# A change to a kernel

A Trainium2 kernel in Tile. Each change is traced through the code before it is run; then its result is given, and at the end why.

## The inputs

From the reference program:

~~~python
D_MODEL = 1024
BATCH = 1
SEQ = 1024
DEPTH = 1
NSA_HEADS = 8
NSA_KV_GROUPS = 2
NSA_HEAD_DIM = 64
CMP_BLOCK = 32
CMP_STRIDE = 16
CMP_HIDDEN = 128
SEL_BLOCK = 64
SEL_TOPK = 8
WINDOW = 512
Q_BLOCK = 128
GLA_HEADS = 4
GLA_DK = 64
GLA_DV = 128
GLA_CHUNK = 64
GLA_LOWRANK = 16
GLA_TAU = 16.0
D_FF = 2816
EPS = 1e-6
NEG_INF = -1e30
FORCE = 1e9
NSA_Q_W = NSA_HEADS * NSA_HEAD_DIM
NSA_KV_W = NSA_KV_GROUPS * NSA_HEAD_DIM
GLA_K_W = GLA_HEADS * GLA_DK
GLA_V_W = GLA_HEADS * GLA_DV
D_MIX = NSA_Q_W + GLA_V_W
IN_SPLITS = (NSA_Q_W, NSA_KV_W, NSA_KV_W, NSA_KV_W, NSA_KV_W, NSA_KV_W, NSA_KV_W, NSA_HEADS * 3, GLA_K_W, GLA_K_W, GLA_V_W, GLA_V_W, GLA_LOWRANK)
D_IN_PROJ = sum(IN_SPLITS)
kernel_name = 'nsa_gla_macaron_hybrid'
_drawn_inputs = setup_inputs
def setup_inputs(seed: int = 0) -> dict:
    key = jax.random.key(seed)
    ks = jax.random.split(key, 24)
    f32 = jnp.float32
    def nrm(k, shape, scale):
        return jax.random.normal(k, shape, f32) * scale
    def gain(k, n):
        return 1.0 + 0.02 * jax.random.normal(k, (DEPTH, n), f32)
    L = DEPTH
    return {
        'x': nrm(ks[0], (BATCH, SEQ, D_MODEL), 1.0),
        'ffn1_norm': gain(ks[1], D_MODEL),
        'ffn1_w_gate': nrm(ks[2], (L, D_MODEL, D_FF), D_MODEL ** -0.5),
        'ffn1_w_up': nrm(ks[3], (L, D_MODEL, D_FF), D_MODEL ** -0.5),
        'ffn1_w_down': nrm(ks[4], (L, D_FF, D_MODEL), D_FF ** -0.5),
        'mix_norm': gain(ks[5], D_MODEL),
        'w_in': nrm(ks[6], (L, D_MODEL, D_IN_PROJ), D_MODEL ** -0.5),
        'nsa_pe_k': nrm(ks[7], (L, CMP_BLOCK, NSA_HEAD_DIM), 0.02),
        'nsa_w1_k': nrm(ks[8], (L, CMP_BLOCK * NSA_HEAD_DIM, CMP_HIDDEN), (CMP_BLOCK * NSA_HEAD_DIM) ** -0.5),
        'nsa_w2_k': nrm(ks[9], (L, CMP_HIDDEN, NSA_HEAD_DIM), CMP_HIDDEN ** -0.5),
        'nsa_pe_v': nrm(ks[10], (L, CMP_BLOCK, NSA_HEAD_DIM), 0.02),
        'nsa_w1_v': nrm(ks[11], (L, CMP_BLOCK * NSA_HEAD_DIM, CMP_HIDDEN), (CMP_BLOCK * NSA_HEAD_DIM) ** -0.5),
        'nsa_w2_v': nrm(ks[12], (L, CMP_HIDDEN, NSA_HEAD_DIM), CMP_HIDDEN ** -0.5),
        'gla_w_a2': nrm(ks[13], (L, GLA_LOWRANK, GLA_K_W), GLA_LOWRANK ** -0.5),
        'gla_b_a': nrm(ks[14], (L, GLA_K_W), 0.1),
        'gla_norm': gain(ks[15], GLA_DV),
        'w_out': nrm(ks[16], (L, D_MIX, D_MODEL), D_MIX ** -0.5),
        'ffn2_norm': gain(ks[17], D_MODEL),
        'ffn2_w_gate': nrm(ks[18], (L, D_MODEL, D_FF), D_MODEL ** -0.5),
        'ffn2_w_up': nrm(ks[19], (L, D_MODEL, D_FF), D_MODEL ** -0.5),
        'ffn2_w_down': nrm(ks[20], (L, D_FF, D_MODEL), D_FF ** -0.5),
        'final_norm': 1.0 + 0.02 * jax.random.normal(ks[21], (D_MODEL,), f32),
    }
def setup_inputs(seed=0):
    import zlib
    import numpy as np
    out = dict(_drawn_inputs(seed))
    spreads = {}
    factors = {'ffn1_norm': 5.148,
     'mix_norm': 3.223,
     'nsa_pe_k': 200.0,
     'nsa_pe_v': 200.0,
     'gla_b_a': 3.404,
     'gla_norm': 21.069,
     'ffn2_norm': 29.276,
     'final_norm': 20.714}
    for name, (base, spread) in spreads.items():
        noise = np.random.default_rng([zlib.crc32(name.encode()), seed]).standard_normal(out[name].shape)
        drawn = base * np.exp(spread * noise) if base else spread * noise
        out[name] = __import__('jax').numpy.asarray(drawn.astype(out[name].dtype))
    for name, factor in factors.items():
        out[name] = (out[name] * factor).astype(out[name].dtype)
    return out
~~~

## The kernel

This version passes the check below. Parts that the changes do not touch are left out, as marked.

~~~python
from contextlib import ExitStack
import concourse.bass as bass
import concourse.tile as tile
from concourse import mybir
F32 = mybir.dt.float32
R32 = mybir.dt.float32r
BF = mybir.dt.bfloat16
I32 = mybir.dt.int32
AF = mybir.ActivationFunctionType
OP = mybir.AluOpType
AX = mybir.AxisListType
PSUM = bass.MemoryType.PSUM
D = 1024
T = 1024
KT = 8
FT = 22
# ... lines 17 to 21 left out
SCR = (3, 0)
# ... lines 23 to 30 left out
class Layer:
# ... lines 32 to 42 left out
        self.idle = []
        self.small = pool("small", 2)
        self.nt = pool("nt", 2)
        self.raw = pool("raw", 3)
        self.ps = pool("ps", 1, space=PSUM)
        self.pp = None
        self.dram = pool("dram", 1, space=bass.MemoryType.DRAM)
# ... lines 50 to 52 left out
        self.hold, self.late, self.begun = None, False, None
        self.side, self.owed, self.turn = [], 0, False
        ctx.enter_context(tc.manual_schedule())
    def tick(self, n=1):
        for _ in range(n):
            if not self.late:
                self.settle()
            if self.owed and (self.turn or not self.side):
                self.owed -= 1
                self.fetch()
                self.turn = False
            elif self.side:
                self.turn = True
                try:
                    next(self.side[0])
                except StopIteration:
                    self.side.pop(0)
                if self.late:
                    self.settle()
# ... lines 72 to 80 left out
        if any(w is self.wtile[i] for w, _ in self.wrest):
            self.settle()
        return self.wtile[i]
    def warm(self, bank, n):
        for _ in range(n):
            self.nc.tensor.matmul(bank, self.blank, self.blank[:, None].to_broadcast([128, 4, 128]), start=True, stop=True,
                                  skip_group_check=True)
# ... lines 88 to 111 left out
    def room(self, kinds):
        return sum(s[1] in kinds for s in self.vacant)
    def take(self, kinds, name, dt=R32, shape=(128, 2, 512)):
        for k in kinds:
            for s in self.vacant:
                if s[1] == k:
                    self.vacant.remove(s)
                    t = s[0].tile(list(shape), dt, name=name, tag="s")
                    self.home[id(t)] = t, s
                    return t
        raise ValueError(f"no slot for {name}")
    def free(self, *tiles):
        for t in tiles:
            self.vacant.append(self.home.pop(id(t))[1])
# ... lines 126 to 146 left out
    def one_bank(self, i):
        return (self.ps if i < 4 else self.pp[1]).tile([128, 512], F32, name="bank", tag=f"b{i}")
# ... lines 149 to 154 left out
    def mm3(self, ps, w, x, first, last):
        mm = self.nc.tensor.matmul
        mm(ps, w[0], x[0], start=first, stop=False, skip_group_check=True)
        mm(ps, w[0], x[1], start=False, stop=False, skip_group_check=True)
        mm(ps, w[1], x[0], start=False, stop=last, skip_group_check=True)
# ... lines 160 to 162 left out
    def raws(self, i, n=3):
        for j in range(i, min(i + n, len(self.wsrc))):
            if j not in self.wraw:
                self.wraw[j] = self.raw.tile([128, 1024], F32, name="raw", tag="raw")
                self.nc.sync.dma_start(self.wraw[j], self.wsrc[j])
    def fetch(self, n=1):
        for _ in range(n):
# ... lines 170 to 183 left out
    def settle(self):
        for w, raw in self.wrest:
# ... lines 186 to 191 left out
    def squares(self, st, x, ts, k, eng, first="acc"):
# ... lines 193 to 203 left out
        if len(st["sums"]) > 2:
            acc, prev, _ = st["sums"]
# ... lines 206 to 211 left out
    def rms(self, st, bank=3, gap=1):
        nc = self.nc
        sums = st["sums"]
# ... lines 215 to 220 left out
        for _ in range(gap):
            yield
        v = self.small.tile([128, 4], F32, name="v")[:, :nt]
        nc.vector.tensor_scalar(v, ss, 1.0 / D, EPS, op0=OP.mult, op1=OP.add)
# ... lines 225 to 228 left out
        st["rb"] = (self.one_bank(bank) if isinstance(bank, int) else bank[1])[:, :nt * 128]
        for tt in range(nt):
            nc.tensor.matmul(st["rb"][:, tt * 128:tt * 128 + 128], r[:, tt:tt + 1].to_broadcast([128, 128]),
                             self.ident, start=(tt == 0), stop=(tt == nt - 1), skip_group_check=True)
        yield
    def norm(self, st, x, h, which, half, bank=3, inplace=False, wait=0, pace=1, gap=1):
        yield
        if len(st["sums"]) > 1:
            self.total(st, self.nc.vector)
        for _ in range(1 + wait):
            yield
        yield from self.rms(st, bank, gap)
        yield from self.normed(st["rb"], x, h, which, half, inplace, pace)
    def normed(self, rb, x, h, which, half, inplace=False, pace=1):
        nc = self.nc
        ts = slice(half * 512, half * 512 + 512)
        lows = []
        for k in range(KT + 2):
            if k > 1:
                lows.pop(0)()
            if k < KT:
# ... lines 250 to 256 stand in the diff
        self.nc.scalar.activation(t[:, 0], src, AF.Copy)
        return lambda: self.nc.vector.tensor_tensor(t[:, 1], src, t[:, 0].bitcast(F32), OP.subtract)
    def lift(self, x, h, which, half, k):
        nc = self.nc
        xk, gain = x[:, k, half * 512:half * 512 + 512], self.gains[:, which, k:k + 1]
# ... lines 262 to 268 stand in the diff
        clock = [0.0]
        def step(n=1):
            clock[0] += n * pace
            while clock[0] >= 1:
                clock[0] -= 1
                yield
        for k in range(4):
            minus(x[:, k, lo], x[:, k, hi], x[:, k, lo])
            yield from step()
            minus(x[:, k, hi], x[:, k + 4, hi], x[:, k, hi])
            yield from step()
            minus(x[:, k + 4, hi], x[:, k + 4, hi], x[:, k, lo])
# ... lines 281 to 288 stand in the diff
            self.reserve = 0
            t = [self.take("TA", name) for _ in range(4)]
            for k in range(4):
                if name == "T4":
                    minus(x[:, 4 + k, lo], x[:, 4 + k, lo], x[:, 4 + k, hi])
                    yield from step()
                if len(lows) == 2:
                    lows.pop(0)()
                    yield from step()
                lows.append(self.halve(t[k], x[:, k0 + k, ts]))
            lows[-1] = lambda low=lows[-1], name=name, t=t: (low(), B.update({name: t}))
# ... lines 300 to 312 stand in the diff
                S.extend(self.take("TA", "S", F32) for _ in range(2))
            return S
        def sums(f, what):
            g, u = raws[f]
            a11, a12, a21, a22 = g[:, :512], g[:, 512:], u[:, :512], u[:, 512:]
            (s1, s2), (s3, s4) = [[t[:, i] for i in range(2)] for t in V[f]]
# ... lines 319 to 325 stand in the diff
            return raws[f][int(q[1]) - 1][:, int(q[2]) * 512 - 512:int(q[2]) * 512]
# ... lines 327 to 341 stand in the diff
                    self.free(raws.pop(f)[1])
                    if f < std - 1:
                        load(f + 2)
                    if f > FT - 3:
                        stream(4)
                if q == "S2" and f < FT - 1:
                    load(f + 1)
            return low
        def product(f, q, b, bank, first, last, post=None, keep=False):
            def mm():
                for _ in range(999):
                    if b in B:
                        break
                    self.tick()
                ps, wt, bt = bank(), W[f, q], B[b]
                for k in range(4):
                    ks = slice(k * 128, k * 128 + 128)
                    self.mm3(ps, (wt[:, 0, ks], wt[:, 1, ks]), (bt[k][:, 0], bt[k][:, 1]), first and k == 0,
                             last and k == 3)
                    if self.idle:
                        self.warm(*self.idle.pop(0))
                    self.tick()
                if not keep:
                    self.free(W.pop((f, q)))
            seq.append(((f, q), lambda kinds: ready(f, q, kinds), mm, post))
        def both(i, banks, post):
            def mm():
                for m, k in ((0, 0), (0, 1), (1, 0), (1, 1), (0, 2), (1, 2), (0, 3), (1, 3)):
                    ks = slice(k * 128, k * 128 + 128)
                    wt, bt = W[0, f"A{m + 1}{i + 1}"], B[f"u{i + 1}1"]
                    self.mm3(banks(m), (wt[:, 0, ks], wt[:, 1, ks]), (bt[k][:, 0], bt[k][:, 1]), i + k == 0,
                             i == 1 and k == 3)
                    if self.idle:
                        self.warm(*self.idle.pop(0))
                    self.tick()
# ... lines 377 to 382 stand in the diff
            return G
        def banks2():
            sets[0] += 1
            return [self.one_bank(2 * ((sets[0] - 1) % 3) + i) for i in range(2)]
        send = lambda dst, src: nc.sync.dma_start(dst, src)
        def sums2(f, t0, t1):
            if f < HK:
                if f >= std:
                    send(bd[1][f], t0)
                t = self.nt.tile([128, 512], F32, name="sq")
                minus(t, t1, t0)
                send(tb[f, :, 0], t)
                send(tb[f, :, 1], t1)
                return
            k, l = f - HK, L.pop(f)
# ... lines 398 to 401 left out
            for q, o in ((2, t0), (3, t1), (7, l[:, 1]), (6, l[:, 0]), (4, t)):
                send(bd[q][k], o)
            self.free(l)
        def partner(f):
            if HK <= f < FT:
                L[f] = self.take("RTA", "l", F32)
                send(L[f], tb[f - HK])
        def plain(f, half):
            def gate():
# ... lines 411 to 415 left out
                    z, u, p = *[self.nt.tile([128, 512], F32, name=n) for n in ("hf", "sq")], (z, u)
                    nc.vector.tensor_tensor(z, p[0], scale, OP.mult)
                nc.scalar.activation(t, z, AF.Tanh, scale=0.5)
                if scale is not None:
                    nc.vector.tensor_tensor(u, p[1], scale, OP.mult)
                nc.vector.scalar_tensor_tensor(t, t, 1.0, z, op0=OP.add, op1=OP.mult)
                nc.vector.tensor_tensor(t, t, u, OP.mult)
                if half:
                    sums2(f, t0, t)
                    self.free(L.pop(f))
                else:
                    send(bd[1][f], t)
            def bank(m):
                if (f, half) not in Q:
                    Q[f, half] = banks2()
                if half and m and f not in L:
                    L[f] = self.take("TA", "l", F32)
                    send(L[f][:, 0], bd[1][f])
                return Q[f, half][m]
            kind = "u" if "u11" in B and not half else ""
            if kind and f == 0:
                for i in range(2):
                    both(i, bank, (lambda: todo.append([late, gate])) if i else None)
                return
            for m in range(2):
                for i in range(2):
                    product(f, f"A{m + 1}{i + 1}", f"{kind}{i + 1}{half + 1}", lambda m=m: bank(m), i == 0, i == 1,
                            (lambda: todo.append([late if half == 0 else 1, gate])) if m and i else None, half == 0)
        def snap(dst, src):
            nc.scalar.activation(dst, src, AF.Copy)
        def strassen(f):
            def pair():
# ... lines 448 to 453 stand in the diff
                return Z[f]
            st = {}
# ... lines 456 to 472 stand in the diff
                nc.scalar.activation(t, z, AF.Tanh, scale=0.5)
                def more():
                    nc.vector.scalar_tensor_tensor(t, t, 1.0, z, op0=OP.add, op1=OP.mult)
                    nc.vector.tensor_tensor(t, t, G[0][:, 1], OP.mult)
                todo.append([0, more])
            def p4():
                t = st["t"]
                nc.vector.tensor_tensor(G[0][:, 0], Y.pop(f), G[0][:, 0], OP.add)
                nc.vector.tensor_tensor(t, t, G[0][:, 0], OP.mult)
                sums2(f, t, st["t1"])
            y = lambda: Y[f]
            return {1: lambda: product(f, "A11", "11", pair, True, True, p1),
                    2: lambda: product(f, "A12", "21", z, True, True, p2),
                    6: lambda: product(f, "S2", "T2", pair, False, True, p6),
                    7: lambda: product(f, "S3", "T3", y, True, True),
                    5: lambda: product(f, "S1", "T1", pair, False, True, p5),
                    3: lambda: product(f, "S4", "22", pair, False, True, p3),
                    4: lambda: product(f, "A22", "T4", y, False, True, p4)}
# ... lines 491 to 505 left out
        for key, srcs in loads:
            uses[key] = 1 if key[0] in ("R", "M") else len(srcs)
        def stream(room, n=99):
            while loads and n and self.room("TA") > room and (len(have) < AHEAD2 or not room):
                key, srcs = loads.pop(0)
# ... lines 511 to 527 left out
        def ready2(q, k, kinds):
            j, i, lows, after = k // 2, k % 2, [], []
            s = stock()[k % 4 // 2][:, k % 2]
            def wt(q, src):
# ... lines 532 to 567 left out
        def second(q, k):
            one = q in (1, 6, 5, 3)
            half, og = {1: (0, 0), 2: (0, 0), 6: (0, 1), 7: (1, 1), 5: (1, 1), 4: (0, 1), 3: (1, 0)}[q]
            ts = slice(half * 512, half * 512 + 512)
            def mm(js, ks, cs=slice(0, 512)):
                if one not in banks:
                    banks[one] = [self.one_bank(i) for i in ((0, 1, 6, 7) if one else (2, 3, 4, 5))]
                for j in js:
                    for k in ks:
                        a, b, o = a2[q, k], b2[q, k], slice(j * 128, j * 128 + 128)
                        self.mm3(banks[one][j][:, cs], (a[:, 0, o], a[:, 1, o]), (b[:, 0, cs], b[:, 1, cs]),
                                 q in (1, 2, 7) and k == 0, k == HK - 1)
                        self.tick()
            def done(ks):
                for k in ks:
                    self.free(a2.pop((q, k)), b2.pop((q, k)))
            def store(j, cs=slice(0, 512)):
                ot, tc = og * 4 + j, slice(ts.start + cs.start, ts.start + cs.stop)
                nc.vector.scalar_tensor_tensor(x_[0][:, ot, tc], banks[one][j][:, cs], 0.25, x_[0][:, ot, tc],
                                               op0=OP.mult, op1=OP.add)
                if q in (2, 3, 4, 5):
                    hooks["post"](tc, ot)
            def whole():
                if (q, k) in ((6, 0), (6, 2), (6, 4)):
                    x_[1](*((1, 1), (0, 1), (1, 0))[k // 2])
                mm(range(4), (k,))
                done((k,))
            make = lambda kinds: ready2(q, k, kinds)
            last = range(HK - 4, HK)
            if q != 3 or k < last[0]:
                seq.append((("2", q, k), make, whole, (lambda: [store(j) for j in range(4)]) if k == HK - 1 else None))
                return
            seq.append((("2", q, k), make, lambda: None, None))
            if k == HK - 1:
                for cs in hooks.get("parts", (slice(0, 512),)):
                    for j in range(4):
                        seq.append((("3", j), None, lambda j=j, cs=cs: mm((j,), last, cs),
                                    lambda j=j, cs=cs: store(j, cs)))
                seq.append((("3", 4), None, lambda: done(last), None))
        for half in range(2):
# ... lines 608 to 618 stand in the diff
                groups[f][i]()
        second(1, 0)
        groups[FT - 1][3]()
        second(1, 1)
        groups[FT - 1][4]()
        turn = len(seq)
# ... lines 625 to 636 left out
        gone = {"A11": "11", "A12": "21", "S2": "T2", "S3": "T3", "S1": "T1", "S4": "22", "A22": "T4"}
        made, at_ = set(), [0, None, 0]
        self.pos = pos = [0]
        def settle():
# ... lines 641 to 643 left out
        def step(i=None):
            n = at_[0]
            key, make = seq[n][:2]
            if make and key not in made:
                kinds = "TAR" if n < turn else "TA"
                if key == self.hold and n > i:
                    return False
                if key[0] == "2":
                    if (i is None or n > i) and self.room("TA") < (6 if key[1] == 5 else 5):
                        return False
                    stream(7 if n >= turn else 4)
# ... lines 655 to 661 stand in the diff
                if low:
                    low()
            at_[0] += 1
            return True
        def go():
            for i, (key, _, mm, post) in enumerate(seq):
                while at_[0] < len(seq) and at_[0] <= i + LOOK and step(i):
                    pass
                if at_[2] <= i:
                    settle()
                if i == turn:
                    x_[:] = hooks["x"]()
                    x_[1](0, 0)
                if key in hooks:
                    hooks[key]()
                mm()
                pos[0] += 1
                if key[0] == FT - 1 and key[1] in gone:
                    self.free(*B.pop(gone[key[1]]))
                for t in todo:
                    t[0] -= 1
                for t in [t for t in todo if t[0] < 0]:
                    todo.remove(t)
                    t[1]()
# ... lines 686 to 693 stand in the diff
        self.nbank = bank
        self.begun = self.fm(i, [h], 0, KT, n), n
    def fm(self, i, h, half, often=2, end=KT):
        (p, start), self.begun = self.begun or (self.bank(), 0), None
        w = self.weight(i)
        for k in range(start, end):
            ks = slice(k % 4 * 128, k % 4 * 128 + 128)
            wk, hk = w[k // 4], h[half][k]
            self.mm3(p, (wk[:, 0, ks], wk[:, 1, ks]), (hk[:, 0], hk[:, 1]), k == 0, k == KT - 1)
            if k % often == often - 1:
                self.tick()
        return p
    def fm2(self, i, h, half):
        p, w = self.bank(), self.weight(i)
        for k in range(KT):
            wk = w[k // 4][:, 0, k % 4 * 128:k % 4 * 128 + 128]
            for n in range(2):
                self.nc.tensor.matmul(p, wk, h[half][k][:, n], start=(k + n == 0), stop=(k == KT - 1 and n == 1),
                                      skip_group_check=True)
            if k % 2:
                self.tick()
        low = self.nt.tile([128, 512], F32, name="sq")[:64]
        self.nc.scalar.activation(low, p[64:], AF.Copy)
        self.nc.vector.tensor_tensor(low, p[:64], low, OP.add)
        return low
    def tm(self, p, ws, n, h, i, ks=range(KT), first=True, last=True):
        half, ts = i // 4, slice(i % 4 * 128, i % 4 * 128 + 128)
        per = 1024 // n
        mm = self.nc.tensor.matmul
# ... lines 723 to 764 left out
    def gla(self, h, qk, la, gv, wr, og_dram, one, work):
# ... lines 766 to 805 left out
        def scores(i, p):
            A = p[:, :, 256:].rearrange("p j (r t) -> p j r t", r=2)
# ... lines 808 to 876 left out
        D, og = {}, None
# ... lines 878 to 919 left out
    def compress(self, X, Kc, Vc, one):
# ... lines 921 to 923 left out
        W = []
        for b in range(2):
            W.append([one.tile([128, 16, 128], F32, name="w1"), one.tile([128, 64], F32, name="w2"),
                      one.tile([128, 16], F32, name="pe")])
# ... lines 928 to 930 left out
        def product(b):
            w1, _, pe = W[b]
            m = one.tile([128, 16, 128], F32, name="m", bufs=1)
            nc.gpsimd.tensor_tensor(m, w1, pe[:, :, None].to_broadcast([128, 16, 128]), OP.mult)
            return m
        m = product(0)
        yield
        for b, (w1, w2, pe) in enumerate(W):
# ... lines 939 to 961 left out
            p2 = p[:, 256:]
# ... lines 963 to 989 left out
        for r, half in [(0, 0), (0, 1)] + [(r, half) for half in HF for r in (1, 2, 3)]:
            p = self.fm(w + r, h, half, 2 if half == HF[0] else 1) if r else q0[half]
            q = early() if (r, half ^ HF[0]) in EQ else st.tile([128, 4, 2, 128], R32, name="q")
            qf = self.nt.tile([128, 512], F32, name="hf")
# ... lines 994 to 1016 left out
        def multiply(p, j, i, ks=range(KT)):
# ... lines 1018 to 1030 left out
    def compressed(self, b, Q, masks, scr, small, bank, out, pcd, seld):
# ... lines 1032 to 1065 left out
        if b >= 4:
# ... lines 1067 to 1075 left out
            add = cs[:, 64:128].rearrange("p (b s) -> p b s", b=4)
# ... lines 1077 to 1082 left out
        for _ in range(Y2 + (b >= 4 or b == 0)):
# ... lines 1084 to 1125 left out
        for _ in range(delay):
# ... lines 1127 to 1166 left out
    def attention(self, queries, Q, pcd, K1, K2, V, og_dram, h0, masks, first, store):
        nc, tc, ins, gates, Vc = self.nc, self.tc, self.ins, self.gates, self.Vc
        with ExitStack() as ctx:
            pp = ctx.enter_context(tc.tile_pool(name="pp", bufs=PB))
            tp = ctx.enter_context(tc.tile_pool(name="tp", bufs=5))
            one = ctx.enter_context(tc.tile_pool(name="one", bufs=1))
# ... lines 1173 to 1202 left out
            mm = nc.tensor.matmul
            late, slot, stored = [], [0], [0]
# ... lines 1205 to 1209 left out
            def tiles(b, br, g, P, st):
                lo, nk = P[0]["lo"], P[0]["nk"]
                heads = [p for u in P for p in u["p"]]
                def step(k):
# ... lines 1214 to 1226 left out
                    def product():
                        if br and k == 0:
                            st["o", g] = self.pair()[:, 0] if (b, g) == ORDER[-1] else self.one_bank(2)
                            mm(st["o", g], Vc[:, g], st["pc"][:, g], start=True, stop=False, skip_group_check=True)
                        o, v = st["o", g], V[:, lo + k, 2 * br + g]
                        last = not br and k == nk - 1
                        mm(o, v, pt[:, 0], start=False, stop=False, skip_group_check=True)
                        mm(o, v, pt[:, 1], start=False, stop=last, skip_group_check=True)
                        if last:
                            ends.append((collect(b, g, o), slot[0]))
                            next(ends[-1][0])
# ... lines 1238 to 1247 left out
                lo = self.nt.tile([128, 512], F32, name="hf")[:64]
# ... lines 1249 to 1294 left out
            for n, (b, g, br, rs) in enumerate(units):
# ... lines 1296 to 1301 left out
                take = []
                if work:
                    owed += quota
                    take = [work.pop(0) for _ in range(min(int(owed), len(work)))]
# ... lines 1306 to 1350 left out
    def mixer(self, x, h, w, free_x, new_x):
        nc, tc, ins = self.nc, self.tc, self.ins
        xs = self.xs
# ... lines 1354 to 1357 left out
        with ExitStack() as c2:
# ... lines 1359 to 1361 left out
            with ExitStack() as c1:
                one = c1.enter_context(tc.tile_pool(name="one", bufs=1))
# ... lines 1364 to 1368 left out
                def ev(i, half, p):
# ... lines 1370 to 1378 left out
                    else:
                        p2 = p.rearrange("p (n j e) -> p n j e", j=8, e=2)
# ... lines 1381 to 1412 left out
            work = c2.enter_context(tc.tile_pool(name="work", bufs=2))
# ... lines 1414 to 1429 left out
        with ExitStack() as c3:
# ... lines 1431 to 1461 left out
            Qf, Q, room, there, due, ended = {}, {}, [], [], [], []
            def load(n):
                if EARLY[n] // 4 in there:
                    Qf[n] = plain(n)
                    nc.sync.dma_start(Qf[n][:, 0], Qfd[EARLY[n]].rearrange("p r t -> p (r t)"))
                    nc.sync.dma_start(Qf[n][:, 1], self.bias[EARLY[n]].bitcast(F32))
                else:
                    due.append(n)
# ... lines 1470 to 1478 left out
            def chain(n, slot):
# ... lines 1480 to 1486 left out
                if slot not in room[2]:
                    room[2][slot] = self.ring[SCR[slot // 2]][(slot > 1) ^ slot % 2][0].tile([128, 1024], F32, name="scr", tag="s")
                words, banks, scr = room
                c = self.compressed(
                    b, Qf[n], masks, scr[slot], words[:, slot * 128:slot * 128 + 128], lambda: banks[slot],
                    lambda: self.raw.tile([128, 1024], F32, name="raw", tag="raw").bitcast(R32)
# ... lines 1493 to 1501 left out
            with tc.tile_pool(name="st", bufs=1, side="right") as st:
# ... lines 1503 to 1525 left out
        load = lambda half: [nc.sync.dma_start(x[:, k:k + 2, half * 512:half * 512 + 512],
# ... lines 1527 to 1542 left out
    def run(self, ffn=True):
# ... lines 1544 to 1557 left out
        raws = {}
        def one(w, f, m, part=None):
            if not part:
                t = self.take("RTA", "up", F32, (128, 1024)) if m else self.raw.tile([128, 1024], F32, name="raw", tag="raw")
                raws.setdefault(f, [None, None])[m] = t
            cs = slice(0, 1024) if part is None else slice(part * 512, part * 512 + 512)
            nc.sync.dma_start(raws[f][m][:, cs], w[f, m][:, cs])
        def loader(w):
            def load(f):
                for m in range(2):
                    one(w, f, m)
            return load
# ... lines 1570 to 1574 left out
        def load_x(half, k, n=2):
            nc.sync.dma_start(x[:, k:k + n, half * 512:half * 512 + 512], ins["xT"][half, k // 2, :, k % 2:k % 2 + n])
        w1, w2 = ins["w_f1"], ins["w_f2"]
# ... lines 1578 to 1592 left out
        ns, B = [{}, {}], {f"u{i + 1}{half + 1}": h[half][4 * i:4 * i + 4] for i in range(2) for half in range(1)}
# ... lines 1594 to 1602 left out
        def first(std):
# ... lines 1604 to 1609 left out
            rb = rms_of[0] = self.take("TA", "rb", F32)
            for half, t0 in enumerate((0, 24)):
# ... lines 1612 to 1615 left out
                for k in range(KT):
# ... lines 1617 to 1619 left out
                    self.squares(ns[half], x, slice(half * 512, half * 512 + 512), k, nc.vector, "hf" if half else "acc")
                    yield from until(t0 + k + 1)
                    if half and t0 + k == 30:
                        nc.scalar.activation(rb[:, 0], ns[0]["rb"], AF.Copy)
                self.total(ns[half], nc.vector)
            yield from until(36)
            for _ in range(2):
                next(rms[1])
            yield from until(40)
            for _ in range(2):
                next(rms[1])
            yield from until(41)
            yield from self.normed(ns[1]["rb"], x, h, 0, 1, True, 2.5)
            B["12"], B["22"] = h[1][:4], h[1][4:]
            for k in range(KT):
                nc.vector.scalar_tensor_tensor(x[:, k, :512], x[:, k, :512], self.gains[:, 0, k:k + 1], rb[:, 0],
                                               op0=OP.mult, op1=OP.mult)
                yield
            while self.pos[0] < 4 * std:
                yield
            lows = []
            for k in range(KT + 2):
                if k > 1:
                    lows.pop(0)()
                if k < KT:
                    lows.append(self.halve(h[0][k], x[:, k, :512]))
# ... lines 1646 to 1652 stand in the diff
        ns2 = [{}, {}]
        self.xs = self.dram.tile([128, KT, T], F32, name="xs")
        hm, xb, acc = [None, None], [None], [None]
        def post(ts, ot):
            half, xx = ts.start // 512, xb[0]
            if acc[0] is None:
                acc[0] = self.take("TA", "acc", F32)
            if "acc" not in ns2[half]:
                ns2[half]["acc"] = self.nt.tile([128, 512], F32, name="acc", bufs=1) if half else acc[0][:, 0]
            self.squares(ns2[half], xx, ts, ot, nc.vector)
            if ot % 4 == 3:
                ks = slice(ot - 3, ot + 1)
                nc.sync.dma_start(self.xs[:, ks, ts], xx[:, ks, ts])
                self.total(ns2[half], nc.vector)
            if ot == (3 if half else 7):
                self.drain()
                self.side.append(mixed(half))
        def mixed(half):
            hm[half] = [self.take("A", "h") for _ in range(KT)]
            self.late = half == 1
            for n, _ in enumerate(self.norm(ns2[half], xb[0], hm, 1, half, 2 + half, False, 0 if half else 5,
                                            1 if half else 3, 1 - half)):
                yield
                if n == 2:
                    self.late = False
            if not half:
                self.free(acc[0])
        def again(src):
            def load(half, og):
                ks, ts = slice(og * 4, og * 4 + 4), slice(half * 512, half * 512 + 512)
                if len(src.shape) == 3:
                    nc.sync.dma_start(xb[0][:, ks, ts], src[:, ks, ts])
                else:
                    for i in range(2):
                        k = og * 4 + 2 * i
                        nc.sync.dma_start(xb[0][:, k:k + 2, ts], src[half, k // 2])
            def back():
                self.close_slots()
                xb[0] = new_x()
                return xb[0], load
            return back
        std, rms_of = 4, [None]
        self.open_banks(False)
        step, settle, go = self.ffn(w1, B, lambda: rms_of[0][:, 0], std, 5, loader(w1), raws,
                                    {"post": post, "x": again(ins["xT"]), (10, "A22"): self.round_consts,
                                     ("2", 3, 2): lambda: self.raws(0), ("3", 0): lambda: self.later(2),
                                     (std, "A11"): lambda: self.free(*B.pop("12"), rms_of[0])})
        blank = self.one_bank(7)
        self.warm(blank, 9)
        self.idle = [(blank, n) for n in (4, 0, 0, 1)]
        begin(step, settle)
        self.side.append(first(std))
        go()
        self.later(4)
        while hm[1] is None:
            self.tick()
        self.close_slots()
        self.open_banks(True)
        x, h, rest = self.mixer(xb[0], hm, 0, free_x, new_x)
        ns3, hg = [{}, {}], [None, None]
# ... lines 1713 to 1719 stand in the diff
                if half:
                    while hg[1] is None:
                        yield
                for n, _ in enumerate(self.norm(ns3[half], x, hg, 2, half, 6 + half, True, 2 * half, 1 + 1.4 * half,
                                                1 - half)):
# ... lines 1725 to 1732 stand in the diff
            x = xb[0]
            for _ in range(wait):
                yield
            def scaled(k):
                nc.vector.scalar_tensor_tensor(x[:, k, ts], x[:, k, ts], self.gains[:, 3, k:k + 1], st["rb"],
                                               op0=OP.mult, op1=OP.mult)
            def send(k, n=2, queue=nc.sync):
                queue.dma_start(self.out[:, k:k + n, ts], x[:, k:k + n, ts])
            def two(k):
                scaled(k)
                scaled(k + 1)
                send(k)
            if ts.stop < T:
                yield from self.rms(st, bank)
                for k in range(0, KT, 2):
# ... lines 1748 to 1756 left out
                    send(k)
# ... lines 1758 to 1760 left out
            self.warm(blank, 3)
            for n, _ in enumerate(self.rms(st, bank)):
                if n == 0:
                    self.warm(blank, 4)
                    for k in (5, 6, 7):
                        nc.scalar.activation(x[:, k, ts], x[:, k, ts], AF.Copy, scale=self.gains[:, 3, k:k + 1])
                if n < 2 and held:
                    held.pop(0)()
            rb = self.nt.tile([128, 512], F32, name="hf")[:, :ts.stop - ts.start]
            nc.scalar.activation(rb, st["rb"], AF.Copy)
            for k in (5, 6, 7):
                nc.gpsimd.tensor_tensor(x[:, k, ts], x[:, k, ts], rb, OP.mult)
                send(k, 1, nc.scalar)
# ... lines 1774 to 1776 left out
            send(4, 1)
        def post2(ts, ot):
            half = ts.start // 512
            if acc[0] is None:
                acc[0] = self.take("TA", "acc", F32)
            if half and ot < 4 and ts.start not in out:
                out[ts.start] = {"n": 4, "sums": [acc[0][:, 1, ts.start - 512:ts.stop - 512]]}
            st = out.setdefault(ts.start if half and ot < 4 else half, {"acc": acc[0][:, half]})
            self.squares(st, xb[0], ts, ot, nc.vector)
            if ot % 4 == 3 and (ot == 7 or not half):
                self.total(st, nc.vector)
# ... lines 1788 to 1795 stand in the diff
                ot = i % KT
                if half and i in (4, 6):
                    self.nbank += 1
                p = self.fm(i, h, half)
                nc.vector.tensor_tensor(x[:, ot, ts], x[:, ot, ts], p, OP.add)
                if half or ot < 5:
                    self.later(1)
                if half == 0 and i == 3:
                    rest()
                self.squares(ns3[half], x, ts, ot, nc.vector)
                if ot % 2:
# ... lines 1807 to 1823 stand in the diff
        while self.stacks:
            self.close_slots()
        free_x()
        self.pp[0].close()
def build(tc, ins, out, dbg=None, **kw):
    with ExitStack() as ctx:
        Layer(ctx, tc, ins, out, dbg or {}).run(**kw)
def pack(inputs):
# ... lines 1832 to 1838 left out
    for n in (1, 2):
        t = lambda w: w.reshape(8, 128, 22, 128).transpose(2, 1, 0, 3).reshape(22, 128, 1024)
        r[f"w_f{n}"] = np.stack([t(a[f"ffn{n}_w_gate"][0]), t(a[f"ffn{n}_w_up"][0]),
                                 a[f"ffn{n}_w_down"][0].reshape(22, 128, 1024)], 1)
    w = a["w_in"][0]
    at = dict(q=0, kc=512, vc=640, ks=768, vs=896, kw=1024, vw=1152, gn=1280, gq=1304, gk=1560, gv=1816,
              gr=2328, ga=2840)
    col = lambda n, o=0, m=128: w[:, at[n] + o:at[n] + o + m]
    zero = lambda m: np.zeros((D, m), np.float32)
# ... lines 1848 to 1855 left out
    tiles += [feat(col(n)) for n in ("ks", "kw")]
# ... lines 1857 to 1869 left out
def constants():
# ... lines 1871 to 1906 left out
    add = np.where(ok, np.where(forced, f(1e9), f(0)), f(-1e9)).reshape(128, 64)
# ... lines 1908 to 1910 left out
def kernel(**inputs):
# ... lines 1912 to 1916 left out
    for name, a in pack(inputs).items():
        arrays[f"in_{name}_dram"] = a
        ins[name] = nc.dram_tensor(f"in_{name}_dram", a.shape, mybir.dt.from_np(a.dtype),
# ... lines 1920 to 1926 left out
~~~

## The check

Each version is built for the chip and then run in the instruction-level simulator with its race detector on. The run must end, and the outputs must be finite and agree with the reference within bounds. A version can fail by a data race, a semaphore race, a deadlock, NaN or inf, wrong values, a read of memory that it has not written, or a refusal by the build. The simulator fills memory that was never written with NaN and refuses most reads of bytes that still belong to an earlier tile. Tile gives a tile its slot at its first write; tiles of one tag take their slots in the order in which the code first writes them, while other ready work may be reordered; a deadlock over slots is found when the kernel is built. The race detector takes semaphore waits and drains, with what follows from them, as order. Queue order serves between TensorE's matmuls and transposes, except in the row-tile case below; on another engine it does not order a compute instruction's write after an earlier compute instruction's read, whatever the distance. It also counts as data races, when nothing orders them, two engines on one PSUM bank and 32-partition quadrant, reads included; two matmuls from different row tiles of one tiling mode into one bank and quadrant; and two Pool instructions in which different Q7 cores both read or both write the same 16 partitions, the cores being counted from each operand's start partition. A wait on an engine's compute instruction covers its earlier compute instructions. Most reads of SBUF or PSUM bytes last written under another tensor's name are refused, padding included.

## Change 1, to the kernel above

~~~diff
--- before.py
+++ after.py
@@ -250,7 +250,7 @@
                 hf = x[:, k, ts] if inplace else self.nt.tile([128, 512], F32, name="hf")
                 nc.vector.scalar_tensor_tensor(hf, x[:, k, ts], self.gains[:, which, k:k + 1], rb,
                                                op0=OP.mult, op1=OP.mult)
-                lows.append(self.halve(h[half][k], hf))
+                lows.append(self.halve(h[half][k], hf) if h[half][k] else lambda: None)
             for _ in range(int((k + 1) * pace) - int(k * pace)):
                 yield
     def halve(self, t, src):
@@ -262,7 +262,7 @@
         hi = h[half][k][:, 0]
         nc.scalar.activation(hi, xk, AF.Copy, scale=gain)
         nc.vector.scalar_tensor_tensor(h[half][k][:, 1], xk, gain, hi.bitcast(F32), op0=OP.mult, op1=OP.subtract)
-    def combine(self, x, B, std, pace=1):
+    def combine(self, x, B, n0, pace=1):
         nc = self.nc
         lo, hi = slice(0, 512), slice(512, T)
         minus = lambda o, p, q: nc.vector.tensor_tensor(o, p, q, OP.subtract)
@@ -281,8 +281,8 @@
             yield from step()
         lows = []
         for name, k0, ts in (("T2", 4, hi), ("T3", 0, hi), ("T1", 0, lo), ("T4", 4, lo)):
-            while self.room("TA") < (5 if self.pos[0] >= 8 * std - 2 else 9):
-                self.reserve = 4 * (self.pos[0] >= 8 * std)
+            while self.room("TA") < (5 if self.pos[0] >= n0 - 2 else 9):
+                self.reserve = 4 * (self.pos[0] >= n0)
                 if lows:
                     lows.pop(0)()
                 yield
@@ -300,13 +300,15 @@
         while lows:
             lows.pop(0)()
             yield from step()
-    def ffn(self, w, B, rb, std, late, load, raws, hooks):
+    def ffn(self, w, B, rb, std, late, load, raws, hooks, D=0):
         nc = self.nc
         S, V, G, W, X, Y, Z, Q, L = [], {}, [], {}, {}, {}, {}, {}, {}
         todo, seq, sets = [], [], [(2 - 2 * std) % 3]
         HK = FT // 2
         bd = {q: self.dram.tile([HK, 128, 512], F32, name=f"b{q}") for q in (1, 2, 6, 7, 4, 3)}
         tb = self.dram.tile([HK, 128, 2, 512], F32, name="tb")
+        pd = self.dram.tile([FT, 128, 512], F32, name="pd") if D else None
+        E, H = {}, []
         minus = lambda o, p, q: nc.vector.tensor_tensor(o, p, q, OP.subtract)
         def stock():
             if not S:
@@ -319,7 +321,21 @@
             for o, p, q, op in ((s1, a21, a22, OP.add), (s2, s1, a11, OP.subtract), (s3, a11, a21, OP.subtract)) \
                     if what else ((s4, a12, s2, OP.subtract),):
                 nc.vector.tensor_tensor(o, p, q, op)
+        def ahead(j, parts=(0, 1)):
+            if j not in E:
+                E[j] = self.raw.tile([128, 1024], F32, name="raw", tag="raw")
+            for i in parts:
+                if 2 * j + i < D:
+                    nc.sync.dma_start(E[j][:, i * 512:i * 512 + 512], w[2 * j + i, 0, :, 512:])
+        def kept():
+            if not H:
+                H.append(self.take("TA", "kept", F32))
+            return H[0]
+        def early(f, q):
+            return q == "A12" and f < D
         def source(f, q):
+            if early(f, q):
+                return E[f // 2][:, f % 2 * 512:f % 2 * 512 + 512]
             if q[0] == "S":
                 i = int(q[1]) - 1
                 return V[f][i // 2][:, i % 2]
@@ -327,15 +343,25 @@
         def ready(f, q, kinds):
             if q == "A11" and f >= std:
                 V[f] = [self.take("RTA", "v", F32) for _ in range(2)]
-            if q == "A12" and f >= std:
+            if q == "A12" and f >= max(std, D):
                 sums(f, 0)
             a = source(f, q)
             t = W[f, q] = self.take(kinds, "wt")
             nc.scalar.activation(t[:, 0], a, AF.Copy)
             def low():
                 nc.vector.tensor_tensor(t[:, 1], a, t[:, 0].bitcast(F32), OP.subtract)
+                if early(f, q):
+                    if f % 2 or f == D - 1:
+                        E.pop(f // 2)
+                        if f + 5 < D:
+                            ahead(f // 2 + 3)
+                        elif f // 2 == (D - 1) // 2 - 2:
+                            load(0)
+                    return
                 if q == "A11" and f >= std:
                     sums(f, 1)
+                if q == "S2" and f < D:
+                    sums(f, 0)
                 if q in ("S1", "S4"):
                     self.free(V[f][q == "S4"])
                 if q == "A22":
@@ -377,6 +403,40 @@
             for m in range(2):
                 q = f"A{m + 1}{i + 1}"
                 seq.append(((0, q), lambda kinds, q=q: ready(0, q, kinds), mm if m else lambda: None, post if m else None))
+        def first2():
+            def mm():
+                ps = [one(f) for f in range(2)]
+                for k in range(4):
+                    ks = slice(k * 128, k * 128 + 128)
+                    for f in range(2):
+                        wt, bt = W[f, "A12"], B["21"]
+                        self.mm3(ps[f], (wt[:, 0, ks], wt[:, 1, ks]), (bt[k][:, 0], bt[k][:, 1]), k == 0, k == 3)
+                        if self.idle:
+                            self.warm(*self.idle.pop(0))
+                        self.tick()
+                for f in range(2):
+                    self.free(W.pop((f, "A12")))
+            for f in range(2):
+                seq.append(((f, "A12"), lambda kinds, f=f: ready(f, "A12", kinds), mm if f else lambda: None,
+                            (lambda: [save(f)() for f in range(2)]) if f else None))
+        def one(f):
+            Z[f] = self.one_bank((f + sets[0]) % 6)
+            return Z[f]
+        def save(f):
+            def post():
+                t = kept()[:, f % 2]
+                snap(t, Z.pop(f))
+                send(pd[f], t)
+                if f == D - 1:
+                    recall(0)
+            return post
+        def recall(f):
+            if f < D:
+                send(kept()[:, f % 2], pd[f])
+        def weigh(f):
+            if f < D and rb() is not None:
+                t = kept()[:, f % 2]
+                nc.vector.tensor_tensor(t, t, rb(), OP.mult)
         def extra():
             if not G:
                 G.extend(self.take("TA", "g", F32) for _ in range(2))
@@ -448,6 +508,7 @@
                 if f not in X:
                     X[f], Y[f] = [self.one_bank((f - FT) % 2 * 2 + i) for i in range(2)]
                     partner(f)
+                    recall(f + 1)
                 return X[f]
             def z():
                 Z[f] = self.one_bank(4 + f % 2)
@@ -456,17 +517,24 @@
             def p1():
                 st["a"] = self.nt.tile([128, 512], F32, name="hf")
                 snap(st["a"], X[f])
+                if f < D:
+                    if f == 0:
+                        weigh(0)
+                    p2()
             def p2():
                 a = st["a"]
                 t = st["t"] = extra()[1][:, f % 2]
-                nc.vector.tensor_tensor(a, Z.pop(f), a, OP.add)
+                nc.vector.tensor_tensor(a, kept()[:, f % 2] if f < D else Z.pop(f), a, OP.add)
                 nc.scalar.activation(t, a, AF.Tanh, scale=0.5)
                 todo.append([0, lambda: nc.vector.scalar_tensor_tensor(t, t, 1.0, a, op0=OP.add, op1=OP.mult)])
             def p6():
                 snap(extra()[0][:, 0], X[f])
             def p5():
                 snap(G[0][:, 1], X[f])
-                todo.append([0, lambda: nc.vector.tensor_tensor(G[0][:, 1], Y[f], G[0][:, 1], OP.add)])
+                def more():
+                    nc.vector.tensor_tensor(G[0][:, 1], Y[f], G[0][:, 1], OP.add)
+                    weigh(f + 1)
+                todo.append([0, more])
             def p3():
                 z = X.pop(f)
                 t = st["t1"] = self.nt.tile([128, 512], F32, name="acc", bufs=1)
@@ -608,11 +676,18 @@
             for f in range(std):
                 plain(f, half)
         groups = {f: strassen(f) for f in range(std, FT)}
+        if D:
+            begun = "begun" in hooks
+            if begun:
+                first2()
+            for f in range(2 * begun, D):
+                product(f, "A12", "21", lambda f=f: one(f), True, True, save(f))
         for f in range(std, FT):
             groups[f][1]()
             if f > std:
                 groups[f - 1][3]()
-            groups[f][2]()
+            if f >= D:
+                groups[f][2]()
             if f > std:
                 groups[f - 1][4]()
             for i in (6, 7, 5):
@@ -655,7 +730,7 @@
                 elif i is not None and n > i and self.room(kinds) < 2 + self.reserve:
                     return False
                 made.add(key)
-                if key[1] in ("A11", "A12"):
+                if key[1] in ("A11", "A12") or key == (0, "S2"):
                     settle()
                 low = at_[1]
                 at_[1:] = make(kinds), n
@@ -686,8 +761,10 @@
                 if post:
                     post()
                 if i == turn - 1:
-                    self.free(*G)
+                    self.free(*G, *H)
             self.free(*S, *s2.values())
+        if D:
+            hooks["ahead"] = ahead
         return step, settle, go
     def begin(self, i, h, n, bank):
         self.begun = self.one_bank(bank), 0
@@ -1646,7 +1723,7 @@
                 if k in (5, 9):
                     B["21" if k > 5 else "11"] = h[0][k - 5:k - 1]
                 yield
-            yield from self.combine(x, B, std)
+            yield from self.combine(x, B, 8 * std)
             while self.pos[0] < 8 * std:
                 yield
             to_slots()
@@ -1713,7 +1790,7 @@
         xs = self.dram.tile([128, KT, T], F32, name="xs2")
         self.open_banks(False)
         raws.clear()
-        B, std = {}, 2
+        B, late2 = {}, FT
         out = {}
         def second(x):
             for half in range(2):
@@ -1725,8 +1802,10 @@
                     if half and n == 4:
                         self.hold = None
                     yield
-                B[f"1{half + 1}"], B[f"2{half + 1}"] = hg[half][:4], hg[half][4:]
-            yield from self.combine(x, B, std)
+                if not half:
+                    B["11"] = hg[half][:4]
+                B[f"2{half + 1}"] = hg[half][4:]
+            yield from self.combine(x, B, late2)
             to_slots()
         held = []
         def finish(st, ts, bank, wait):
@@ -1788,8 +1867,9 @@
             if ot == (3 if half else 7):
                 self.side.append(finish(st, ts, 2 + (ts.start > 0) + (ts.start > 512), 6 if ts.stop < T else 1))
         acc[0] = None
-        step, settle, go = self.ffn(w2, B, lambda: None, std, 1, loader(w2), raws,
-                            {"post": post2, "x": again(xs), "parts": (slice(0, 256), slice(256, 512)), (std, "A11"): lambda: self.free(*B.pop("12"))})
+        hooks2 = {"post": post2, "x": again(xs), "parts": (slice(0, 256), slice(256, 512))}
+        step, settle, go = self.ffn(w2, B, lambda: None, 0, 1, loader(w2), raws, hooks2, late2)
+        ahead = hooks2["ahead"]
         for half in range(2):
             ts = slice(half * 512, half * 512 + 512)
             for i in range(2 * half, KT + 2 * half):
@@ -1807,17 +1887,18 @@
                     ks = slice(ot - 1, ot + 1)
                     nc.sync.dma_start(xs[:, ks, ts], x[:, ks, ts])
                 if half and ot == 5:
-                    loader(w2)(0)
+                    ahead(0)
                 if half and ot in (7, 0):
                     step()
                     settle()
             self.free(*h[half])
-            hg[half] = [self.take("AT" if half else "TA", "h") for _ in range(KT)]
+            hg[half] = [None] * 4 * half + [self.take("AT" if half else "TA", "h") for _ in range(KT - 4 * half)]
             if half == 0:
                 self.side.append(second(x))
         self.unring()
-        loader(w2)(1)
-        self.hold = (1, "A11")
+        ahead(1)
+        ahead(2)
+        self.hold = (4, "A12")
         go()
         self.drain()
         self.free(acc[0])
~~~

### Trace

1. Hunks in order.
- `normed`: skips `halve` where `h[half][k]` is None, through a truth test.
- `combine`: `std` becomes `n0`; slot thresholds.
- `ffn` gains `D`, DRAM tile `pd` [22,128,512], `E`, `H`.
- `ahead` (tag "raw", pool `raw`, 3 slots), `kept` (one slot, F32 [128,2,512]), `early`, `source`.
- `ready`: `sums(f, 0)` moves to the low part of S2; `E` popped; `ahead`/`load(0)` chained.
- `first2`, `one` (banks `(f + sets[0]) % 6`), `save`, `recall`, `weigh`.
- `pair` calls `recall(f + 1)`; `p1` calls `p2`; `p2` reads `kept()`; `p5` adds `weigh`.
- Sequence: D early A12 products; group product 2 skipped for f < D.
- `step`: `settle()` also at `(0, "S2")`; `H` freed at `turn - 1`; `hooks["ahead"]`.
- `run`: FFN1 passes `8 * std`; FFN2 has std = 0, D = 22; `B["12"]` dropped; `hg[1][:4]` None; hold key `(4, "A12")`.

2. FFN1. D = 0: `early` is false, `max(std, D)` = 4, `recall` and `weigh` do nothing, `H` is empty, `n0` = 32 = 8·4. The key `(0, "S2")` never occurs, since Strassen starts at f = 4. Does the parameter `D` hide the global D = 1024? The printed uses of the global, `1.0 / D` in `rms` and `np.zeros((D, m), np.float32)` in `pack`, are outside `ffn`. FFN1 emits the same instructions.

3. Truth test on `h[half][k]`. Tiles are now evaluated as booleans; the Trainium skill does not say how a tile answers. An object without a special method is true, and a length would be 128. For k = 0..3 of half 1, the in-place scaling of `x` still happens, and `combine` reads it; `B["22"] = hg[1][4:]` holds the four real tiles. With std = 0 no `plain` product is made, so "12" is not needed; `gone` names 11, 21, T2, T3, T1, 22, T4, and all seven are freed at f = 21, including "21" at key `(21, "A12")`, its last use.

4. Raw ring, 3 slots. `ahead(0)` writes E0 (gate columns 512: for f = 0, 1), and `ahead(1)`, `ahead(2)` follow after `unring()`. The two `step()` calls at half 1, i = 7 (ot 7) and i = 8 (ot 0) come after `ahead(0)` at ot 5 and make (0,A12), (1,A12), both from E0. The low of f = 1 pops E0 and, with 1 + 5 < 22, calls `ahead(3)` already at i = 8. Order of first writes: E0, E3, E1, E2. Is a slot missing? E0's readers (`activation` and the subtraction) are traced before `ahead(3)`, so three tiles E3, E1, E2 are live. Then f = 3 pops E1, `ahead(4)`; f = 5 → E5; f = 7 pops E3 → E6; f = 15 → E10. f = 17: 22 < 22 false, 8 == 10 − 2 true → `load(0)`, live E9, E10, raws[0][0]: three. f = 19 and 21 load nothing. No more than three at once. Whether mixer weights still use the ring at i = 8 sits in `fetch` and `later`, which are left out; the replaced `loader(w2)(0)` took one raw slot at ot 5, and this version takes a second one three trips later, after E0 is read out.

5. Both halves of each `E[j]` are written: 2j + 1 ≤ 21 < 22 for j ≤ 10. `a12` in `sums` is `g[:, 512:]`, which matches `w[f, 0, :, 512:]`.

6. Banks of the early products. `sets[0]` = (2 − 0) % 3 = 2, and `banks2` is never called with std = 0. Banks: f = 0 → 2, f = 3 → 5, f = 4 → 0, f = 20 → 4, f = 21 → 5. Banks 6 and 7 belong to the norm (`6 + half`), disjoint. Each product starts with `first and k == 0`, and `save` snaps the bank right after `mm()`. Strassen f = 0 takes banks (0 − 22) % 2·2 = 0 and 1, last used by f = 16 and 17, both popped from `Z` and read.

7. `kept` and `pd`. For each f: ACT writes `kept[:, f%2]`, a DMA sends it to `pd[f]`. At f = 21, `recall(0)` writes half 0 after the send of `pd[20]` from that half; same tile, tracked by Tile. Then `pair(0)` recalls 1 into half 1, after the send of `pd[21]`. `p1(0)` calls `p2`, reading half 0. `pair(1)` recalls 2 into half 0, traced after `p2(0)`. `pair(20)` recalls 21; `pair(21)` asks for 22, refused by `f < D`. Every `pd[f]` is written before it is read, and the read-back is ordered by dependency tracking on a pool DRAM tile, as with `send(L[f], tb[...])`. `weigh` is idle because `rb()` is None.

8. Operands. `snap(t, Z)` is ACT, PSUM to SBUF fp32. `tensor_tensor(a, kept, a)` has two SBUF inputs, both from partition 0, so the same-quadrant rule of the Trainium skill ("VectorE: DVE Perf Modes") holds.

9. Timing of `p2` inside `p1`. It writes `G[1][:, f%2]` at product 1 of f, before group f−1's products 3 and 4; `p4(f-1)` works on the other parity. `p4(f-2)` ran after (f−2,A22), which precedes (f,A11). The tile `a` ("hf") is last read by the `todo` item, run after the next product's `mm()` and before its post. Does `G[0]` clash? `p2` touches only `G[1]`.

10. Moved `sums(f, 0)`. It computes `s4 = a12 - s2`. The low of A11 runs `sums(f, 1)` (writes s2) after `make` of the next key. For f > 0 the next key is (f−1,S4), then (f−1,A22), then (f,S2): s2 is written before S2's `activation` reads it. For f = 0 the next key is (0,S2) itself, and the new `key == (0, "S2")` settles first, closing that gap. s4 is written in S2's low, before S4 is made in the next group. Is `raws[f][0]` still held then? `load(f + 1)` follows `sums(f, 0)` in the same low; the pop happens at (f,A22), later. `load(0)` at f = 17 supplies f = 0; `f < std - 1` is never true.

11. Slots and progress. Early product f needs only `B["21"]`, from half 0, and `product` ticks until it exists. `hold = (4, "A12")` only stops look-ahead (`n > i`). `pos` reaches 22 at the end of the early products, where `n0` = 22 lowers the threshold to 5 from pos 20. Extra slot: `kept`; saved: four `hg[1]` tiles, so T tiles find at least as much room as before. `V[0]` is taken with "RTA" after `unring()`. The total slot count and `LOOK` are left out, so a "no slot" error cannot be counted.

12. Weighing. No printed line gives an unordered access, an unwritten read or a wrong operand. Remaining risks lie in unseen code: slot count, the raw ring at i = 8, and the truth test. The riskiest new access is S2's read of s2 at f = 0, closed by `or key == (0, "S2")`; next is the reuse of `kept` halves, closed by the trace order `p2(f)` before `recall(f + 2)`. The forecast is a pass.

Verdict before the run: it passes the check (chance of passing: 77 in 100).

### Result

The version passed the check. It also gave the right result on a Trainium2 chip.

## Why change 1 passed

A near version read memory that it had not written, or went out of bounds:

~~~text
RuntimeError: Attempt to read data for sbuf tensor v_12441 (id: 1584) accessed memory that's potentially conflicting with
  - wt_12340 (line 119, 
~~~

From that version to this one:

~~~diff
--- before.py
+++ after.py
@@ -731,5 +731,5 @@
                     return False
                 made.add(key)
-                if key[1] in ("A11", "A12"):
+                if key[1] in ("A11", "A12") or key == (0, "S2"):
                     settle()
                 low = at_[1]
~~~

The fragile place is the deferred `low` in `step`: `at_[1:] = make(kinds), n` runs before the previous key's `low()`. `sums(f, 1)`, the first writer of `s2` in `V[f][0]`, sits in the `low` of (f, A11), and `ready(f, "S2")` reads `s2` at once in `nc.scalar.activation(t[:, 0], a, AF.Copy)`. The rule comes from the code: A11's `low` must be traced before S2 is made.

In the original kernel (f, A12) lay between the two, and `key[1] in ("A11", "A12")` called `settle()`. The change skips `groups[f][2]()` for f < D. For f > 0, (f−1, S4) and (f−1, A22) still intervene. For f = 0 the keys are adjacent, and `or key == (0, "S2")` settles first. The body of `settle` is not printed; the near run indicates that it runs the pending `low`.

Without that clause the simulator refused a read of `v_12441` over bytes of `wt_12340`: a fresh `v` tile in a slot last written as a `wt` tile, both from `take`. The message names no instruction; the reader is likely that activation in `ready(0, "S2")`. On a chip it would likely round stale bytes into the high half of the S2 weights, while the low half, made in S2's own `low`, comes after `sums(0, 1)` (not run). This version's correctness on hardware rests on its chip run, not on the simulator.

The trace in hindsight. Step 10 decided it: (0, S2) directly follows (0, A11), and the new `settle()` condition puts the write of `s2` first; step 12 ranked this the riskiest access, matching the near version's message. Steps 4 and 10 assume what the unprinted `settle` does; step 4 also leaves `fetch` and `later` open. Step 3 guessed how a tile answers a truth test, and step 11's "at least as much room as before" had no slot total behind it. The pass settles these: the build accepted the truth test, found slots, and the three-slot raw ring did not deadlock.

To carry over. Where a scheduler defers one item's second half until the next item is made, and a change removes an item from the sequence, list the neighbours anew for the first trip and check that each deferred write is traced before its first reader.
